# A change to a kernel

A Trainium2 kernel in raw Bass for eight cores. Each change is traced through the code before it is run; then its result is given, and at the end why.

## The inputs

From the reference program:

~~~python
D_MODEL = 1024
BATCH = 1
SEQ = 1024
DEPTH = 1
HEAD_DIM = 64
NSA_HEADS = 8
NSA_KV = 2
SWA_HEADS = 8
SWA_KV = 2
SWA_WINDOW = 128
NSA_CMP_LEN = 32
NSA_CMP_STRIDE = 16
NSA_CMP_HIDDEN = 4 * HEAD_DIM
NSA_SEL_LEN = 64
NSA_TOP_N = 16
NSA_WINDOW = 512
BLOCK_Q = 128
SEL_Q_BLOCK = 64
D_FF = 4 * D_MODEL
LN_EPS = 1e-5
NEG_INF = -1e30
FORCE_SCORE = 1e9
NSA_Q = NSA_HEADS * HEAD_DIM
NSA_KVW = NSA_KV * HEAD_DIM
SWA_Q = SWA_HEADS * HEAD_DIM
SWA_KVW = SWA_KV * HEAD_DIM
IN_SIZES = (NSA_Q, NSA_KVW, NSA_KVW, NSA_KVW, NSA_KVW, NSA_KVW, NSA_KVW, 3 * NSA_HEADS, SWA_Q, SWA_KVW, SWA_KVW, D_MODEL, D_MODEL)
IN_COLS = sum(IN_SIZES)
kernel_name = "nsa_swa_sink_hybrid_deepnorm"
_drawn_inputs = setup_inputs
def setup_inputs(seed: int = 0) -> dict:
    key = jax.random.key(seed)
    ks = jax.random.split(key, 18)
    beta = (8.0 * DEPTH) ** -0.25
    def nrm(k, shape, scale):
        return jax.random.normal(k, shape, jnp.float32) * scale
    return {
        "x": nrm(ks[0], (BATCH, SEQ, D_MODEL), 1.0),
        "w_in": nrm(ks[1], (DEPTH, D_MODEL, IN_COLS), D_MODEL ** -0.5),
        "cmp_pos_k": nrm(ks[2], (DEPTH, NSA_CMP_LEN, HEAD_DIM), 0.02),
        "cmp_w1_k": nrm(ks[3], (DEPTH, NSA_CMP_LEN, HEAD_DIM, NSA_CMP_HIDDEN), (NSA_CMP_LEN * HEAD_DIM) ** -0.5),
        "cmp_w2_k": nrm(ks[4], (DEPTH, NSA_CMP_HIDDEN, HEAD_DIM), NSA_CMP_HIDDEN ** -0.5),
        "cmp_pos_v": nrm(ks[5], (DEPTH, NSA_CMP_LEN, HEAD_DIM), 0.02),
        "cmp_w1_v": nrm(ks[6], (DEPTH, NSA_CMP_LEN, HEAD_DIM, NSA_CMP_HIDDEN), (NSA_CMP_LEN * HEAD_DIM) ** -0.5),
        "cmp_w2_v": nrm(ks[7], (DEPTH, NSA_CMP_HIDDEN, HEAD_DIM), NSA_CMP_HIDDEN ** -0.5),
        "sink_logits": nrm(ks[8], (DEPTH, SWA_HEADS), 0.5),
        "w_branch_a": nrm(ks[9], (DEPTH, NSA_Q, D_MODEL), beta * NSA_Q ** -0.5),
        "w_branch_b": nrm(ks[10], (DEPTH, SWA_Q, D_MODEL), beta * SWA_Q ** -0.5),
        "w_out": nrm(ks[11], (DEPTH, D_MODEL, D_MODEL), beta * D_MODEL ** -0.5),
        "ln1_g": 1.0 + nrm(ks[12], (DEPTH, D_MODEL), 0.02),
        "ln1_b": nrm(ks[13], (DEPTH, D_MODEL), 0.02),
        "w_up": nrm(ks[14], (DEPTH, D_MODEL, D_FF), D_MODEL ** -0.5),
        "w_down": nrm(ks[15], (DEPTH, D_FF, D_MODEL), beta * D_FF ** -0.5),
        "ln2_g": 1.0 + nrm(ks[16], (DEPTH, D_MODEL), 0.02),
        "ln2_b": nrm(ks[17], (DEPTH, D_MODEL), 0.02),
    }
def setup_inputs(seed=0):
    import zlib
    import numpy as np
    out = dict(_drawn_inputs(seed))
    spreads = {}
    factors = {'cmp_pos_k': 8.0,
     'cmp_w1_k': 8.0,
     'cmp_w2_k': 7.933,
     'cmp_pos_v': 8.0,
     'cmp_w1_v': 3.642,
     'sink_logits': 8.0,
     'ln1_g': 2.774,
     'ln2_g': 8.172,
     'ln2_b': 8.219,
     'ln1_b': 6.667}
    for name, (base, spread) in spreads.items():
        noise = np.random.default_rng([zlib.crc32(name.encode()), seed]).standard_normal(out[name].shape)
        drawn = base * np.exp(spread * noise) if base else spread * noise
        out[name] = __import__('jax').numpy.asarray(drawn.astype(out[name].dtype))
    for name, factor in factors.items():
        out[name] = (out[name] * factor).astype(out[name].dtype)
    return out
~~~

## The kernel

This version passes the check below. Parts that the changes do not touch are left out, as marked.

~~~python
from contextlib import ExitStack
import numpy as np
import concourse.bass as bass
from concourse import mybir
F32 = mybir.dt.float32
F32R = mybir.dt.float32r
ALU = mybir.AluOpType
ACT = mybir.ActivationFunctionType
CORES = 8
P = 128
SEQ = 1024
D_MODEL = 1024
HEAD_DIM = 64
HEADS = 8
KV = 2
R = HEADS // KV
CMP_LEN = 32
CMP_STRIDE = 16
CMP_HIDDEN = 4 * HEAD_DIM
# ... lines 20 to 25 left out
BRANCHES = 3
HALF = 512
KT = D_MODEL // P
KB = SEQ // P
OWN = SEQ - P
CB = SEQ // CMP_STRIDE
CT = CMP_LEN * HEAD_DIM // P
# ... lines 33 to 37 left out
HT = HALF // P
QUARTER = HALF // 2
QT = QUARTER // P
SUM_PARTS = [slice(0, HALF), slice(HALF, HALF + QUARTER), slice(HALF + QUARTER, D_MODEL)]
QUARTERS = [slice(q, q + QUARTER) for q in range(0, D_MODEL, QUARTER)]
X_PARTS = [(0, slice(0, HALF)), (0, slice(HALF, SEQ))] + [(k, slice(0, SEQ)) for k in range(1, KT)]
# ... lines 44 to 60 left out
UNITS = ([(f"kv{i}", 2, 2 * P) for i in range(KT // 2)] + [("kb", KT, P)]
# ... lines 62 to 69 left out
U = {name: n for n, (name, _, _) in enumerate(UNITS)}
INPUT_READ = U["ks"]
LATE = U["branch0"]
LAST = len(UNITS) - 1
QUERIES_AT = 194
# ... lines 75 to 82 stand in the diff
    for n in members:
        usable = [s for s, place in enumerate(places) if place[1] <= n <= place[2]]
        slot = min(usable, key=lambda s: (holder.get(s, -1), s))
        slots[n] = slot
        before[n] = holder.get(slot)
        uses[n] = count.get(slot, 0)
# ... lines 89 to 93 left out
RAW_SLOT, RAW_BEFORE, RAW_USE = ring(RAW_RING, range(len(UNITS)))
HI_SLOT, HI_BEFORE, _ = ring(HI_RING, SPLIT)
def attention_units():
    units, seg, block = [], 0, 0
    for kind, g in (("swa", 0), ("swa", 1), ("slc", 0), ("wc", 0), ("slc", 1), ("wc", 1)):
# ... lines 99 to 113 left out
T_BANKS = (4, 5)
OUT_BANK, GATE_BANK = 6, 7
# ... lines 116 to 123 stand in the diff
PARTS = [(u, r) for u in ATT for r in range(R)]
TURNED_BEFORE = [0, 0, 0, ATT[1]["block0"] + len(ATT[1]["blocks"])] + [u["block0"] + len(u["blocks"]) for u in ATT[2:4]]
def attention_order():
    keys = [sum(n for _, _, n, _ in u["row"]) for u, _ in PARTS]
    work = {"project_kw": [6.4], "project_ks": [5.2] * 2,
            "scores": [0.08 * (len(u["row"]) - 1) + 2 * (n + 64 * (len(u["row"]) - 1)) / 2400 for (u, _), n in zip(PARTS, keys)], "maxima": [0.1 * len(u["row"]) + n / 960 for (u, _), n in zip(PARTS, keys)],
            "exp": [0.28 * len(u["row"]) + n / 1200 for (u, _), n in zip(PARTS, keys)], "sums": [0.07] * len(PARTS),
            "scale": [0.18 * len(u["row"]) + n / 1000 for (u, _), n in zip(PARTS, keys)],
            "turn": [0.43] * BLOCKS, "high": [0.48] * BLOCKS, "low": [0.6] * BLOCKS, "weigh": [0.43] * BLOCKS,
            "out_part": [0.48] * len(STEP_END), "out": [0.7] * len(STEP_END),
            "o_high": [0.27] * len(STEP_END), "o_low": [0.34] * len(STEP_END),
# ... lines 135 to 141 stand in the diff
    engines = {"pe": ("project_kw", "project_ks", "gelu_turn", "compress", "turn", "weigh", "scores", "piece", "branch_b", "branch_a"),
# ... lines 143 to 149 stand in the diff
    def handover(producer, engine):
# ... lines 151 to 166 stand in the diff
        if kind in ("scores", "maxima", "exp", "sums", "scale"):
            u, r = PARTS[n]
            first_slc = u["number"] == KV
            return {"scores": {"maxima": n if n == KV * R else n - 1, "piece": HIDDEN_PIECES, "ks_low": 4 * KV if first_slc else 0,
# ... lines 171 to 173 left out
        if kind in ("turn", "high", "low", "weigh"):
# ... lines 175 to 179 left out
        gate = n - HIDDEN_PIECES
        return {"project_kw": lambda: {"piece": HIDDEN_PIECES, **split(U["kw"], 1)},
# ... lines 182 to 184 left out
                "ks_high": lambda: {"project_ks": n // (2 * KV) + 1},
                "ks_low": lambda: {"ks_high": 2 * KV * (n // (2 * KV) + 1)},
                "kw_high": lambda: {"project_kw": 1}, "kw_low": lambda: {"kw_high": 1},
                "hidden_out": lambda: {"piece": HIDDEN_PIECES}, "gelu_cube": lambda: {"hidden_out": 1},
                "gelu_tanh": lambda: {"gelu_cube": 1}, "gelu_end": lambda: {"gelu_tanh": 1},
# ... lines 190 to 201 stand in the diff
                "branch_a": lambda: {"branch_b": HEADS, "o_low": KV + 1, **split(U["branch2"], n)}}[kind]()
    ends = {kind: [] for kind in work}
    free = dict.fromkeys(engines, 0.0)
    order = {engine: [] for engine in engines}
    while any(len(ends[kind]) < len(work[kind]) for kind in work):
# ... lines 207 to 214 left out
        _, _, engine, kind, n, start = min(ready)
# ... lines 216 to 220 left out
def layer(nc, x_t, x_own, key_token, query_token, weights, cmp_w2, cmp_pos, sinks, ln, out):
    ctx = ExitStack()
    base = 16512
    def sb(name, at, shape, dt=F32):
        return nc.alloc_sbuf_tensor_at(name, shape, dt, offset=base + int(at * 1024))
    def sem(name):
        return ctx.enter_context(nc.semaphore(name))
# ... lines 228 to 233 left out
    gate = sb("gate", 0.65625, [P, BRANCHES * HEADS])
# ... lines 235 to 250 left out
    xl = sb("xl", 67, [P, KT, SEQ], F32R)
    xh = sb("xh", 99, [P, KT, SEQ], F32R)
# ... lines 253 to 272 left out
    v_all = sb("v_all", 169, [P, V_SLOT[KB], 2 * HEAD_DIM], F32R)
    k_hi["cmp"] = sb("k_hi_cmp", 184, [P, KV, CB], F32R)
# ... lines 275 to 280 stand in the diff
    g_u = sb("g_u", 161, [P, 2 * CMP_HIDDEN])
# ... lines 282 to 288 stand in the diff
    w2 = sb("w2", 206, [P, 2, 3 * HEAD_DIM])
    ln_rows = sb("ln_rows", 107, [P, 4, D_MODEL])
# ... lines 291 to 296 stand in the diff
    relu = [sb(f"relu{i}", (155, 149)[i], [P, HALF]) for i in range(2)]
    xres = sb("xres", 202, [P, D_MODEL])
    usq = [sb(f"usq{i}", 151 + 2 * i, [P, HALF]) for i in range(2)]
    u_hi = [sb(f"u_hi{i}", 157 + 4 * i, [P, HT, P], F32R) for i in range(2)]
    u_lo = [sb(f"u_lo{i}", 159 + 4 * i, [P, HT, P], F32R) for i in range(2)]
    ps = ctx.enter_context(nc.psum_tensor("ps", [P, 8, HALF], F32))
    def wide(bank):
        return ps[:, bank:bank + 2, :].rearrange("p a b -> p (a b)")
    KC_BANK, VC_BANK, KB_BANK, Q_BANK, HIDDEN_BANK = 0, 2, 4, (5, 6), 7
# ... lines 306 to 311 left out
    Y_BANK, MT_BANK = (0, 2), 4
    HT_BANK, UP_BANK, UT_BANK = (0, 1, 4, 5), (2, 3), (4, 5)
# ... lines 314 to 317 left out
    unit_done = sem("unit_done")
    x_loaded = [sem(f"x_loaded{part}") for part in range(len(X_PARTS))]
# ... lines 320 to 326 stand in the diff
    edge_ready = sem("edge_ready")
    pos_in = sem("pos_in")
# ... lines 329 to 336 left out
    t_swa_ready = sem("t_swa_ready")
    t_win_ready = sem("t_win_ready")
# ... lines 339 to 344 stand in the diff
    q_copied = [sem(f"q_copied_{m}") for m in MIXERS]
    q_turned = sem("q_turned")
# ... lines 347 to 379 left out
    sig_ready = sem("sig_ready")
    y_half_done = sem("y_half_done")
# ... lines 382 to 389 stand in the diff
    z_ready = sem("z_ready")
    stats_ready = sem("stats_ready")
# ... lines 392 to 407 left out
    def sum_part(i):
        return ps[:, SUM_BANK[i], 0:SUM_PARTS[i].stop - SUM_PARTS[i].start]
    def unit(buffers, slots, n):
        _, tiles, cols = UNITS[n]
        return buffers[slots[n]][:, 0:tiles * cols].rearrange("p (t c) -> p t c", t=tiles)
    def raw_of(n):
        return unit(w_raw, RAW_SLOT, n)
# ... lines 415 to 418 left out
    def hi_of(n):
        return unit(w_hi, HI_SLOT, n)
    def lo_of(n):
        return unit(w_lo, RAW_SLOT, n)
# ... lines 423 to 432 left out
    def value_block(u, i):
        what, b, _ = u["blocks"][i]
# ... lines 435 to 457 left out
    def _(sp):
        def load_unit(n):
            if RAW_BEFORE[n] is not None:
                sp.wait_ge(unit_done, RAW_BEFORE[n] + 1)
            elif n >= LATE:
                sp.wait_ge(row_max, SEGS)
                if RAW_RING[RAW_SLOT[n]][0] != QUERIES_AT:
# ... lines 465 to 485 stand in the diff
            sp.dma_start(out[:, cols], final[:, cols]).then_inc(stored, 16)
        sp.wait_ge(stored, 16 * len(SUM_PARTS))
    @block.gpsimd
    def _(pool):
# ... lines 490 to 497 left out
        pool.memset(eps[:, :], LN_EPS).then_inc(eps_ready, 1)
# ... lines 499 to 504 stand in the diff
        pool.wait_ge(key_in, 16)
        pool.tensor_scalar(t_slc[:, :], t_slc[:, :], query[:, :], -1.0, ALU.subtract, ALU.mult).then_inc(distance_step, 1)
        pool.wait_ge(distance_step, 1)
        pool.affine_select(out=t_slc[:, :], in_=t_slc[:, :], pattern=[[-1, SEQ]], compare_op=ALU.is_ge,
                           fill=MASKED, base=OWN, channel_multiplier=1).then_inc(t_slc_ready, 1)
# ... lines 510 to 513 left out
        pool.affine_select(out=t_cmp[:, :], in_=t_cmp[:, :], pattern=[[-CMP_STRIDE, CB]], compare_op=ALU.is_ge,
                           fill=MASKED, base=OWN - (CMP_LEN - 1), channel_multiplier=1).then_inc(t_cmp_ready, 1)
        pool.wait_ge(unit_done, U["cmp_w1_3"] + 1)
# ... lines 517 to 523 left out
        def scale(u, r):
# ... lines 525 to 532 left out
        for _, n in ORDER["pool"]:
            scale(*PARTS[n])
    @block.scalar
    def _(act):
        def split(n):
            for half in range(2):
                split_half(n, half)
        def split_half(n, half):
            act.wait_ge(w_loaded[RAW_SLOT[n]], 16 * (RAW_USE[n] + 1))
            done_before = HI_RING[HI_SLOT[n]][3]
            if HI_BEFORE[n] is not None:
                act.wait_ge(unit_done, HI_BEFORE[n] + 1)
            elif done_before:
                act.wait_ge(unit_done, done_before)
            tiles = halves_of(n)[half]
            act.activation(hi_of(n)[:, tiles], unit(w_raw, RAW_SLOT, n)[:, tiles], ACT.Copy).then_inc(w_hi_ready, 1)
        def keys_high(what, bank, copies=range(2 * KV), half=0):
            for copy in copies:
                g, to = divmod(copy, 2)
                rows = slice(g * HEAD_DIM, (g + 1) * HEAD_DIM)
                act.activation(keys_in(k_hi, what, slice(to * HEAD_DIM, (to + 1) * HEAD_DIM), g, half),
                               keys_out(what, bank, rows), ACT.Copy).then_inc(k_hi_ready[what], 1)
        def queries_high(m):
            act.wait_ge(q_turned, MIXERS.index(m) + 1)
            for head in range(HEADS):
                rows = slice((head % 2) * HEAD_DIM, (head % 2 + 1) * HEAD_DIM)
                act.activation(q_st[m][rows, head, :], ps[rows, QT_BANK[m], (head // 2) * P:(head // 2 + 1) * P],
                               ACT.Copy, scale=query_scale(m, head)).then_inc(q_hi_ready, 1)
        def values_high(group):
            if group < len(VALUES) - 1:
                act.wait_ge(v_done, group + 1)
            else:
# ... lines 565 to 570 stand in the diff
            act.wait_ge(x_loaded[part], 16)
            act.activation(xh[:, k, cols], x_raw[:, k, cols], ACT.Copy).then_inc(xh_ready, 1)
        for name in ("kb", "q0", "q1", "q2", "q3"):
            split(U[name])
# ... lines 575 to 591 stand in the diff
            values_high(group)
        def hidden_out():
            act.wait_ge(unit_done, U["cmp_w1_3"] + 1)
            act.activation(g_in[:, :], ps[:, HIDDEN_BANK, :], ACT.Copy).then_inc(hidden_copied, 1)
        def gelu_tanh():
            act.wait_ge(gelu_step, 3)
            act.activation(g_u[:, :], g_t[:, :], ACT.Tanh, scale=float(GELU_IN)).then_inc(tanh_done, 1)
        def gelu_turned():
            act.wait_ge(g_turn_done, 1)
            act.activation(g_turned[:, :, :, :], ps[:, GT_BANK, :].rearrange("p (a b c) -> p a b c", a=2, b=2),
                           ACT.Copy).then_inc(g_turned_ready, 1)
        def compressed_high():
            act.wait_ge(cmp_done, 1)
            act.activation(k_hi["cmp"][:, :, :], ps[:, CMP_BANK, 0:KV * CB].rearrange("p (g c) -> p g c", g=KV),
                           ACT.Copy).then_inc(cmp_hi_ready, 1)
            act.activation(v_cmp[:, :, 0:HEAD_DIM], cmp_values, ACT.Copy).then_inc(cmp_hi_ready, 1)
# ... lines 608 to 616 left out
        def turned_high(t, u, i):
# ... lines 618 to 621 left out
            act.activation(pt_hi[t % PT_RING][0:rows, :, :],
                           ps[0:rows, T_BANKS[t % 2], :].rearrange("p (r q) -> p r q", r=R),
                           ACT.Copy).then_inc(pt_hi_ready, 1)
        def output_part(step):
# ... lines 626 to 628 left out
            act.activation(o_part[:, :, :], ps[HEAD_DIM:P, OUT_BANK, :].rearrange("p (r q) -> p r q", r=R),
                           ACT.Copy).then_inc(o_part_ready, 1)
# ... lines 631 to 635 left out
        def gate_out(c):
# ... lines 637 to 640 left out
        for kind, n in ORDER["act"]:
# ... lines 642 to 651 left out
            elif kind == "ks_high":
# ... lines 653 to 655 left out
                else:
                    act.wait_ge(unit_done, U["ks"] + 1)
                keys_high("slc", KS_BANK + half, [copy], half)
            elif kind == "kw_high":
                act.wait_ge(unit_done, U["kw"] + 1)
# ... lines 661 to 676 left out
            else:
                split_half(*BESIDE[n])
        act.wait_ge(exp_warm, 1)
# ... lines 680 to 689 stand in the diff
            act.activation(rstd[:, n, 0:1], mean_var[:, n, 1:2], ACT.Sqrt, bias=eps[:, :]).then_inc(std_ready, 1)
        deviation(0)
        for q in range(len(QUARTERS)):
# ... lines 693 to 700 stand in the diff
                act.wait_ge(usq_ready, j - 1)
            act.activation(relu[j % 2][:, :], ps[:, UP_BANK[j % 2], :], ACT.Relu).then_inc(relu_ready, 1)
# ... lines 703 to 707 left out
        def hidden_high(j):
            act.wait_ge(u_turned, j + 1)
            if j >= 2:
                act.wait_ge(unit_done, U[f"down{2 * j - 3}"] + 1)
            act.activation(u_hi[j % 2][:, :, :], ps[:, UT_BANK[j % 2], :].rearrange("p (t q) -> p t q", t=HT),
                           ACT.Copy).then_inc(u_hi_ready, 1)
# ... lines 714 to 729 left out
    def _(dve):
        def split(n):
            for half in range(2):
                split_half(n, half)
        def split_half(n, half):
            dve.wait_ge(w_hi_ready, low_parts(n, half))
            tiles = halves_of(n)[half]
            dve.tensor_tensor(lo_of(n)[:, tiles], unit(w_raw, RAW_SLOT, n)[:, tiles], hi_of(n)[:, tiles],
                              ALU.subtract).then_inc(w_lo_ready, 1)
        def keys_low(what, bank, copies=range(2 * KV), half=0):
            dve.wait_ge(k_hi_ready[what], 2 * KV * (half + 1))
            for copy in copies:
                g, to = divmod(copy, 2)
                rows = slice(g * HEAD_DIM, (g + 1) * HEAD_DIM)
                dve.tensor_tensor(keys_in(k_lo, what, slice(to * HEAD_DIM, (to + 1) * HEAD_DIM), g, half),
                                  keys_out(what, bank, rows), keys_in(k_hi, what, rows, g, half),
                                  ALU.subtract).then_inc(k_lo_ready[what], 1)
        def queries_low(m):
            dve.wait_ge(q_hi_ready, HEADS * (MIXERS.index(m) + 1))
            for head in range(HEADS):
                rows = slice((head % 2) * HEAD_DIM, (head % 2 + 1) * HEAD_DIM)
                other = slice((1 - head % 2) * HEAD_DIM, (2 - head % 2) * HEAD_DIM)
                dve.scalar_tensor_tensor(out=q_st[m][other, head, :],
                                         in0=ps[rows, QT_BANK[m], (head // 2) * P:(head // 2 + 1) * P],
                                         scalar=query_scale(m, head), in1=q_st[m][rows, head, :],
                                         op0=ALU.mult, op1=ALU.subtract).then_inc(q_lo_ready, 1)
        def values_low(group):
            dve.wait_ge(v_hi_ready, group + 1)
            slots, found = value_slots(group)
            dve.tensor_tensor(v_all[:, slots, HEAD_DIM:2 * HEAD_DIM], found, v_all[:, slots, 0:HEAD_DIM],
                              ALU.subtract).then_inc(v_lo_ready, 1)
        def blocks(kind):
            dve.wait_ge(pos_in, 16)
            dve.wait_ge(edge_ready, kind + 1)
            for g in range(KV):
                for parity in range(2):
                    rows = slice(parity * HEAD_DIM, (parity + 1) * HEAD_DIM)
# ... lines 767 to 772 stand in the diff
                split(U["kv0"] + k // 2)
            dve.wait_ge(xh_ready, part + 1)
            dve.tensor_tensor(xl[:, k, cols], x_raw[:, k, cols], xh[:, k, cols], ALU.subtract).then_inc(xl_ready, 1)
        split(U["kb"])
# ... lines 777 to 780 left out
        for name in ("q0", "q1", "q2", "q3"):
            split(U[name])
# ... lines 783 to 795 stand in the diff
                          ALU.is_ge, ALU.mult).then_inc(absent_blocks, 1)
        dve.wait_ge(seen_ready, 1)
        dve.wait_ge(gate_ready, 1)
        cmp_gates = gate[:, :].rearrange("p (h b) -> p h b", b=BRANCHES)[:, :, 0]
# ... lines 800 to 812 left out
        def compressed_low():
            dve.wait_ge(cmp_hi_ready, 2)
            dve.tensor_tensor(k_lo["cmp"][:, :, :], ps[:, CMP_BANK, 0:KV * CB].rearrange("p (g c) -> p g c", g=KV),
                              k_hi["cmp"][:, :, :], ALU.subtract).then_inc(cmp_lo_ready, 1)
            dve.tensor_tensor(v_cmp[:, :, HEAD_DIM:2 * HEAD_DIM], cmp_values, v_cmp[:, :, 0:HEAD_DIM],
                              ALU.subtract).then_inc(cmp_lo_ready, 1)
        TABLE = {"swa": (t_swa, t_swa_ready), "slc": (t_slc, t_slc_ready), "win": (t_win, t_win_ready),
                 "cmp": (t_cmp, t_cmp_ready)}
        def maxima(u, r):
            if TURNED_BEFORE[u["number"]]:
                dve.wait_ge(probs_turned, TURNED_BEFORE[u["number"]])
            elif u["kind"] == "swa":
                dve.wait_ge(unit_done, U["cmp_w1_3"] + 1)
            else:
                dve.wait_ge(unit_done, INPUT_READ + 1)
            dve.wait_ge(scores_done, u["part0"] + r + 1)
            head = R * u["g"] + r
            for s, (what, _, keys, at) in enumerate(u["row"]):
# ... lines 831 to 835 left out
                dve.tensor_tensor_reduce(out=probs(u)[:, r, at:at + keys],
                                         in0=score_row(u["part0"] + r)[:, at + score_skip(u, what):at + score_skip(u, what) + keys],
                                         in1=table[:, :],
                                         scale=slope(u["mixer"], head),
# ... lines 840 to 866 left out
        for kind, n in ORDER["dve"]:
# ... lines 868 to 890 left out
        def branch_done(side, half):
            if half == 0:
                dve.wait_ge(y_half_done, side + 1)
            else:
                dve.wait_ge(unit_done, U["branch0"] + 2 * side + 2)
        dve.wait_ge(sig_ready, 1)
        for half, cols in enumerate(halves):
            branch_done(0, half)
            dve.tensor_tensor(side_b[:, cols], sig[:, cols], ps[:, Y_BANK[0] + half, :], ALU.mult).then_inc(gated, 1)
        def merge(half):
            dve.wait_ge(sig_ready, 2)
            branch_done(1, half)
            cols = halves[half]
            dve.tensor_tensor(merged[:, cols], sig[:, D_MODEL + half * HALF:D_MODEL + (half + 1) * HALF],
# ... lines 905 to 922 stand in the diff
                if i < len(SUM_PARTS) - 1:
                    dve.wait_ge(sum_part_done, (len(SUM_PARTS) - 1) * n + i + 1)
                else:
                    dve.wait_ge(unit_done, done_units)
                dve.scalar_tensor_tensor(out=dst[:, cols], in0=rest[:, cols], scalar=ALPHA, in1=sum_part(i),
                                         op0=ALU.mult, op1=ALU.add).then_inc(z_ready, 1)
                dve.wait_ge(z_ready, len(SUM_PARTS) * n + i + 1)
# ... lines 930 to 936 left out
        def centre(n, dst, cols):
            dve.scalar_tensor_tensor(out=dst[:, cols], in0=dst[:, cols], scalar=mean_var[:, n, 0:1],
                                     in1=ln_rows[:, 2 * n, cols], op0=ALU.subtract, op1=ALU.mult).then_inc(centred, 1)
# ... lines 940 to 947 left out
        def normed_low(q):
            dve.wait_ge(ht_hi_ready, q + 1)
            dve.tensor_tensor(turned_lo[:, q * QT:(q + 1) * QT, :],
                              ps[:, HT_BANK[q], 0:QUARTER].rearrange("p (t q) -> p t q", t=QT),
                              turned_hi[:, q * QT:(q + 1) * QT, :], ALU.subtract).then_inc(ht_lo_ready, 1)
# ... lines 953 to 962 left out
        def hidden_low(j):
# ... lines 964 to 970 stand in the diff
            split(U[f"down{2 * j}"])
            if j + 1 < FC:
                split(U[f"down{2 * j + 1}"])
            hidden_low(j)
            if j + 2 < FC:
                split(U[f"up{2 * j + 4}"])
# ... lines 977 to 986 left out
    def _(pe):
        def product(outs, stat_hi, stat_lo, moving_hi, moving_lo, first, last):
            for n, (stat, moving) in enumerate(((stat_hi, moving_hi), (stat_hi, moving_lo), (stat_lo, moving_hi))):
                for to, columns in zip(outs, range(len(outs))):
                    done = pe.matmul(to, stat, moving[columns], start=first and n == 0, stop=last and n == 2)
            return done
        def weights_ready(n, t):
            half, rest = divmod(t, UNITS[n][1] // 2)
            if rest == 0:
                pe.wait_ge(w_lo_ready, low_parts(n, half))
        def whole_ready(n):
            pe.wait_ge(w_loaded[RAW_SLOT[n]], 16 * (RAW_USE[n] + 1))
# ... lines 999 to 1006 left out
        for _ in range(8):
# ... lines 1008 to 1051 left out
        for group, (blocks, bank) in enumerate(VALUES):
# ... lines 1053 to 1086 left out
        def turn_gelu():
            pe.wait_ge(gelu_ready, 1)
            for kind in range(2):
                for f in range(2):
                    at = (2 * kind + f) * P
# ... lines 1092 to 1132 left out
        def turn_probs(t, u, i):
            what, _, at = u["blocks"][i]
# ... lines 1135 to 1159 left out
        def piece_of_unit(piece):
            n, quarter = PIECE_UNITS[piece // 4], piece % 4
            tiles = UNITS[n][1] // 4
            return n, range(quarter * tiles, (quarter + 1) * tiles)
        def hidden_piece(piece):
            n, tiles = piece_of_unit(piece)
            i = n - U["cmp_w1_0"]
# ... lines 1167 to 1178 stand in the diff
            c, k = divmod(piece - HIDDEN_PIECES, KT)
# ... lines 1180 to 1190 stand in the diff
            side = MIXERS.index(m)
            n, t = U["branch0"] + 2 * side + k // 2, k % 2
            if half == 0:
                if k % 2 == 0:
                    pe.wait_ge(o_lo_ready, KV * side + k // 2 + 1)
                weights_ready(n, t)
# ... lines 1197 to 1199 left out
            if half == 1 and t == 1:
                done.then_inc(unit_done, 1)
            elif half == 0 and k == HEADS // 2 - 1:
                done.then_inc(y_half_done, 1)
        for kind, n in ORDER["pe"]:
# ... lines 1205 to 1229 left out
        def turn_merged(half):
# ... lines 1231 to 1233 left out
            for j in range(HT):
                at = half * HALF + j * P
# ... lines 1236 to 1238 left out
        for half in range(2):
# ... lines 1240 to 1246 left out
        def wide_product(k, parts, stat_hi, stat_lo, n, t, first, last):
            weights_ready(n, t)
            return product([sum_part(i) for i in parts], stat_hi[:, k, :], stat_lo[:, k, :],
                           [hi_of(n)[:, t, SUM_PARTS[i]] for i in parts], [lo_of(n)[:, t, SUM_PARTS[i]] for i in parts],
                           first, last)
        def parts_apart(stat_hi, stat_lo, n0, first_k, last_k):
            for i in range(len(SUM_PARTS)):
                for k in range(first_k, last_k):
                    n, t = n0 + (k - first_k) // 2, (k - first_k) % 2
                    done = wide_product(k, (i,), stat_hi, stat_lo, n, t, False, k == last_k - 1)
                    if i == len(SUM_PARTS) - 1 and t == 1:
# ... lines 1258 to 1274 stand in the diff
                at = QUARTERS[q].start + j * P
# ... lines 1276 to 1283 stand in the diff
            if j < 2:
                pe.wait_ge(gated, 4)
            else:
                pe.wait_ge(relu_ready, j - 1)
            for k in range(KT):
# ... lines 1289 to 1296 left out
                if t == KT // 2 - 1:
                    done.then_inc(unit_done, 1)
# ... lines 1299 to 1309 left out
        def down(j):
            pe.wait_ge(u_lo_ready, j + 1)
            if j == 0:
                pe.wait_ge(z_ready, len(SUM_PARTS))
# ... lines 1314 to 1316 left out
            for f in range(HT):
                n, t = U[f"down{2 * j + f // 2}"], f % 2
                done = wide_product(f, range(len(SUM_PARTS)), u_hi[j % 2], u_lo[j % 2], n, t, j == 0 and f == 0, False)
                if t == 1:
                    done.then_inc(unit_done, 1)
# ... lines 1322 to 1329 left out
def weight_units(w_in, cmp_w1_k, cmp_w1_v, w_branch_a, w_branch_b, w_out, w_up, w_down):
# ... lines 1331 to 1341 left out
    for name, count, cols in UNITS:
# ... lines 1343 to 1345 left out
        kind = name.rstrip("0123456789")
# ... lines 1347 to 1353 left out
        elif kind in ("out", "down"):
            found.append(tiles(w_out if kind == "out" else w_down, i * count * P, count, 0, cols))
        else:
            w, parts = sources[kind]
# ... lines 1358 to 1390 left out
~~~

## The check

Each version is built for the chip and then run in the instruction-level simulator with its race detector on. The run must end, and the outputs must be finite and agree with the reference within bounds. A version can fail by a data race, a semaphore race, a deadlock, NaN or inf, wrong values, a read of memory that it has not written, or a refusal by the build. The simulator fills memory that was never written with NaN and refuses most reads of bytes that still belong to an earlier tile.

## Change 1, to the kernel above

~~~diff
--- before.py
+++ after.py
@@ -75,8 +75,8 @@
 RAW_RING = ([(3 + 8 * i, 0, LAST) for i in range(5)] + [(67, INPUT_READ + 6, LAST), (QUERIES_AT, LATE + 3, LAST)]
             + [(at, LATE + 7, LAST) for at in (75, 83, 91, 99, 131, 177)])
 HI_RING = ([(43 + 8 * i, 0, LAST, 0) for i in range(3)] + [(169 + 8 * i, 0, U["q3"], 0) for i in range(2)]
-           + [(186, LATE + 2, LAST, LATE)] + [(at, U["out2"], LAST, U["out0"]) for at in (123, 139)])
-WHOLE = [n for n, (name, _, _) in enumerate(UNITS) if name.startswith(("cmp_w1", "gate"))]
+           + [(186, LATE + 2, LAST, LATE)] + [(at, U["up0"], LAST, U["out0"]) for at in (123, 139)])
+WHOLE = [n for n, (name, _, _) in enumerate(UNITS) if name.startswith("out")]
 SPLIT = [n for n in range(len(UNITS)) if n not in WHOLE]
 def ring(places, members):
     slots, before, uses, holder, count = {}, {}, {}, {}, {}
@@ -116,8 +116,8 @@
 PIECE_UNITS = [n for n, (name, _, _) in enumerate(UNITS) if name.startswith(("cmp_w1", "gate"))]
 PIECES = 4 * len(PIECE_UNITS)
 HIDDEN_PIECES = 4 * 4
-BESIDE = [(n, half) for n in SPLIT if U["kw"] <= n < U["out2"] for half in range(2)]
-LOADS = list(range(U["gate0"], U["out2"]))
+SPLIT0 = U["cmp_w1_1"]
+BESIDE = [(n, half) for n in SPLIT if SPLIT0 <= n < U["out0"] for half in range(2)]
 CLOSING = {u["block0"] + len(u["blocks"]) - 1: u for u in ATT if u["closes"]}
 FIRST_A = 2
 STEP_END = sorted(CLOSING)
@@ -135,7 +135,7 @@
             "ks_high": [0.48] * 4 * KV, "ks_low": [0.6] * 4 * KV, "kw_high": [1.3], "kw_low": [1.6],
             "hidden_out": [0.48], "gelu_cube": [1.7], "gelu_tanh": [0.5], "gelu_end": [1.1], "gelu_turn": [0.43], "exp_table": [1.4], "sigmoid": [2.3, 0.95],
             "gelu_turned": [0.48], "compress": [0.9], "cmp_high": [0.32], "cmp_low": [0.4],
-            "piece": [0.87] * PIECES, "load": [3.0] * len(LOADS), "gate_out": [0.48] * 4,
+            "piece": [0.64] * PIECES, "gate_out": [0.48] * 4,
             "split_high": [UNITS[n][1] * UNITS[n][2] / 2150 for n, _ in BESIDE],
             "split_low": [UNITS[n][1] * UNITS[n][2] / 1800 for n, _ in BESIDE],
             "branch_b": [0.64] * HEADS, "branch_a": [0.64] * FIRST_A}
@@ -143,7 +143,7 @@
                "act": ("out_part", "o_high", "hidden_out", "gelu_tanh", "gelu_turned", "cmp_high", "ks_high", "kw_high",
                        "high", "exp", "gate_out", "exp_table", "sigmoid", "split_high"),
                "dve": ("out", "o_low", "gelu_cube", "gelu_end", "cmp_low", "kw_low", "low", "sums", "maxima", "ks_low",
-                       "split_low"), "pool": ("scale",), "dma": ("load",)}
+                       "split_low"), "pool": ("scale",)}
     eager = {"split_high": -0.3, "split_low": -0.3, "piece": -0.1, "branch_b": -0.1, "branch_a": -0.1,
              "project_kw": -0.2, "project_ks": -0.2}
     engine_of = {kind: engine for engine, kinds in engines.items() for kind in kinds}
@@ -151,16 +151,12 @@
         return 0.2 if "pe" in (engine_of[producer], engine) else 0.14
     def unit_end(n, slot):
         if n is None:
-            return {"piece": PIECES} if slot is not None and HI_RING[slot][3] else {}
+            return {"piece": PIECES} if HI_RING[slot][3] else {}
         if n < U["cmp_w1_0"]:
             return {}
         if n in (U["kw"], U["ks"]):
             return {"project_kw": 1} if n == U["kw"] else {"project_ks": 2}
-        if n >= U["branch2"]:
-            return {"branch_a": FIRST_A}
         return {"piece": 4 * (PIECE_UNITS.index(n) + 1)} if n in PIECE_UNITS else {"branch_b": HEADS}
-    def loaded(n):
-        return {"load": LOADS.index(n) + 1} if n in LOADS else {}
     def split(n, half):
         return {"split_low": sum(part <= (n, half) for part in BESIDE)}
     def needs(kind, n):
@@ -190,12 +186,11 @@
                 "gelu_turn": lambda: {"gelu_end": 1}, "gelu_turned": lambda: {"gelu_turn": 1},
                 "compress": lambda: {"gelu_turned": 1}, "cmp_high": lambda: {"compress": 1},
                 "cmp_low": lambda: {"cmp_high": 1},
-                "piece": lambda: {"project_ks": 2 * (gate >= 0), **loaded(PIECE_UNITS[n // 4]),
+                "piece": lambda: {"project_ks": 2 * (gate >= 0), **split(PIECE_UNITS[n // 4], n % 4 // 2),
                                   "hidden_out": gate >= 0, "gate_out": max(0, gate) // KT},
                 "exp_table": lambda: {"gelu_tanh": 1}, "sigmoid": lambda: {"exp": len(PARTS), "gate_out": 2 * (n + 1)},
                 "gate_out": lambda: {"piece": HIDDEN_PIECES + KT * (n + 1), "compress": 1},
-                "load": lambda: {**unit_end(RAW_BEFORE[LOADS[n]], None), **({"project_ks": 2} if RAW_BEFORE[LOADS[n]] is None else {})},
-                "split_high": lambda: {**unit_end(HI_BEFORE[BESIDE[n][0]], HI_SLOT[BESIDE[n][0]]), **loaded(BESIDE[n][0])},
+                "split_high": lambda: unit_end(HI_BEFORE[BESIDE[n][0]], HI_SLOT[BESIDE[n][0]]),
                 "split_low": lambda: {"split_high": n + 1},
                 "branch_b": lambda: {"piece": PIECES, "maxima": len(PARTS), "o_low": n % (HEADS // 2) // 2 + 1,
                                      **split(U["branch0"] + n % (HEADS // 2) // 2, n % 2)},
@@ -275,6 +270,8 @@
     k_lo["cmp"] = sb("k_lo_cmp", 184.5, [P, KV, CB], F32R)
     v_cmp = sb("v_cmp", 185, [CB, KV, 2 * HEAD_DIM], F32R)
     cx_raw = [sb(f"cx_raw{i}", 131 + 8 * i, [P, CT, KV * CB]) for i in range(2)]
+    cx_lo = [sb(f"cx_lo{i}", 131 + 8 * i, [P, CT, KV * CB], F32R) for i in range(2)]
+    cx_hi = [sb(f"cx_hi{i}", 147 + 8 * i, [P, CT, KV * CB], F32R) for i in range(2)]
     vt_rows = sb("vt_rows", 163, [P, TURNED_TOKENS])
     g_in = sb("g_in", 157, [P, 2 * CMP_HIDDEN])
     g_t = sb("g_t", 159, [P, 2 * CMP_HIDDEN])
@@ -282,7 +279,8 @@
     g_out = sb("g_out", 163, [P, 2 * CMP_HIDDEN])
     g_turned = sb("g_turned", 157, [P, 2, 2, P])
     sig = sb("sig", 157, [P, 2 * D_MODEL])
-    xo = sb("xo", 186, [P, KT, P])
+    xoh = sb("xoh", 186, [P, KT, P], F32R)
+    xol = sb("xol", 190, [P, KT, P], F32R)
     q_st = {m: sb(f"q_st_{m}", QUERIES_AT + 4 * i, [P, HEADS, P], F32R) for i, m in enumerate(MIXERS)}
     q_rows = sb("q_rows", 202, [P, 2, HALF])
     t_slc = sb("t_slc", 202, [P, SEQ])
@@ -291,6 +289,7 @@
     merged = sb("merged", 147, [P, D_MODEL])
     final = sb("final", 147, [P, D_MODEL])
     side_b = sb("side_b", 151, [P, D_MODEL])
+    turned = sb("turned", 165, [P, KT, P])
     turned_hi = sb("turned_hi", 165, [P, KT, P], F32R)
     turned_lo = sb("turned_lo", 169, [P, KT, P], F32R)
     h = sb("h", 173, [P, D_MODEL])
@@ -320,7 +319,7 @@
     idle_ready = sem("idle_ready")
     xh_ready = sem("xh_ready")
     xl_ready = sem("xl_ready")
-    xo_in = sem("xo_in")
+    own_copied = sem("own_copied")
     ident_step = sem("ident_step")
     ident_ready = sem("ident_ready")
     eps_ready = sem("eps_ready")
@@ -339,6 +338,8 @@
     absent_blocks = sem("absent_blocks")
     t_cmp_ready = sem("t_cmp_ready")
     cx_ready = sem("cx_ready")
+    cx_hi_ready = sem("cx_hi_ready")
+    cx_lo_ready = sem("cx_lo_ready")
     selected_half_done = sem("selected_half_done")
     k_hi_ready = {what: sem(f"k_hi_ready_{what}") for what in KEYS}
     k_lo_ready = {what: sem(f"k_lo_ready_{what}") for what in KEYS}
@@ -382,8 +383,7 @@
     gated = sem("gated")
     merged_ready = sem("merged_ready")
     merged_turned = sem("merged_turned")
-    mt_hi_ready = sem("mt_hi_ready")
-    mt_lo_ready = sem("mt_lo_ready")
+    mt_ready = sem("mt_ready")
     sum_part_done = sem("sum_part_done")
     xres_in = sem("xres_in")
     ln_in = [sem(f"ln_in{i}") for i in range(2)]
@@ -465,21 +465,20 @@
                     sp.wait_ge(values_done, BLOCKS)
             elif n > INPUT_READ:
                 sp.wait_ge(unit_done, INPUT_READ + 1)
+                sp.wait_ge(own_copied, 2)
             sp.dma_start(unit(w_raw, RAW_SLOT, n), weights[n]).then_inc(w_loaded[RAW_SLOT[n]], 16)
         for part, (k, cols) in enumerate(X_PARTS):
             if part == 0 or (k % 2 == 0 and k > 0):
                 load_unit(U["kv0"] + k // 2)
             sp.dma_start(x_raw[:, k, cols], x_t[k][:, cols]).then_inc(x_loaded[part], 16)
-        load_unit(U["kb"])
-        sp.dma_start(xo[:, :, :], x_t[:, :, OWN:SEQ].rearrange("k p s -> p k s")).then_inc(xo_in, 16)
-        for n in range(U["q0"], U["out2"]):
+        for n in range(U["kb"], U["up0"]):
             load_unit(n)
         sp.wait_ge(row_max, SEGS)
         sp.dma_start(xres[:, :], x_own).then_inc(xres_in, 16)
         sp.wait_ge(probs_turned, ATT[5]["block0"])
         for i in range(4):
             sp.dma_start(ln_rows[:, i, :], ln[i].partition_broadcast(P)).then_inc(ln_in[i // 2], 16)
-        for n in range(U["out2"], len(UNITS)):
+        for n in range(U["up0"], len(UNITS)):
             load_unit(n)
         for part, cols in enumerate(SUM_PARTS):
             sp.wait_ge(shifted, len(QUARTERS) + part + 1)
@@ -499,6 +498,9 @@
         for kind in range(2):
             blocks = cx_raw[kind][:, :, :].rearrange("p t (g c) -> p t g c", g=KV)
             pool.memset(blocks[:, :, :, CB - 1:CB], 0.0).then_inc(edge_ready, 1)
+        pool.wait_ge(xl_ready, len(X_PARTS))
+        pool.tensor_copy(xoh[:, :, :], xh[:, :, OWN:SEQ]).then_inc(own_copied, 1)
+        pool.tensor_copy(xol[:, :, :], xl[:, :, OWN:SEQ]).then_inc(own_copied, 1)
         pool.wait_ge(q_turned, 2)
         pool.dma_start(t_slc[:, :], key_token.partition_broadcast(P)).then_inc(key_in, 16)
         pool.wait_ge(query_in, 16)
@@ -565,6 +567,9 @@
                 act.wait_ge(unit_done, U["v1"] + 1)
             slots, found = value_slots(group)
             act.activation(v_all[:, slots, 0:HEAD_DIM], found, ACT.Copy).then_inc(v_hi_ready, 1)
+        def blocks_high(kind):
+            act.wait_ge(cx_ready, 2 * KV * (kind + 1))
+            act.activation(cx_hi[kind][:, :, :], cx_raw[kind][:, :, :], ACT.Copy).then_inc(cx_hi_ready, 1)
         for part, (k, cols) in enumerate(X_PARTS):
             if part == 0 or (k % 2 == 0 and k > 0):
                 split(U["kv0"] + k // 2)
@@ -575,17 +580,21 @@
         act.wait_ge(unit_done, U["kb"] + 1)
         keys_high("swa", KB_BANK)
         split(U["v0"])
-        split(U["v1"])
         act.wait_ge(unit_done, U["q1"] + 1)
         act.activation(q_rows[:, 0, :], ps[:, Q_BANK[0], :], ACT.Copy).then_inc(q_copied[0], 1)
+        split(U["v1"])
         act.wait_ge(unit_done, U["q3"] + 1)
         act.activation(q_rows[:, 1, :], ps[:, Q_BANK[1], :], ACT.Copy).then_inc(q_copied[1], 1)
+        blocks_high(0)
+        split(U["cmp_w1_0"])
         act.wait_ge(vt_done, 1)
         act.activation(vt_rows[:, :], ps[:, VT_BANK, 0:TURNED_TOKENS], ACT.Copy).then_inc(vt_copied, 1)
         queries_high("swa")
         for group in range(len(VALUES)):
             if group == 3:
                 queries_high("nsa")
+            if group == 1:
+                blocks_high(1)
             if group == len(VALUES) - 1:
                 act.wait_ge(unit_done, U["v1"] + 1)
                 act.activation(gate[:, :], ps[:, VALUES[group][1], 3 * KVW:VALUE_COLS], ACT.Sigmoid).then_inc(gate_ready, 1)
@@ -680,10 +689,9 @@
         act.activation(warm[:, :], eps[:, :], ACT.Sqrt).then_inc(sqrt_warm, 1)
         for half in range(2):
             act.wait_ge(merged_turned, half + 1)
-            act.activation(turned_hi[:, half * HT:(half + 1) * HT, :],
-                           ps[:, MT_BANK + half, :].rearrange("p (t q) -> p t q", t=HT), ACT.Copy).then_inc(mt_hi_ready, 1)
-            split(U[f"out{half + 2}"])
-        for name in ("up0", "up1", "up2"):
+            act.activation(turned[:, half * HT:(half + 1) * HT, :],
+                           ps[:, MT_BANK + half, :].rearrange("p (t q) -> p t q", t=HT), ACT.Copy).then_inc(mt_ready, 1)
+        for name in ("up0", "up1", "up2", "up3"):
             split(U[name])
         def deviation(n):
             act.wait_ge(var_ready, n + 1)
@@ -693,8 +701,6 @@
             act.wait_ge(h_turned, q + 1)
             act.activation(turned_hi[:, q * QT:(q + 1) * QT, :],
                            ps[:, HT_BANK[q], 0:QUARTER].rearrange("p (t q) -> p t q", t=QT), ACT.Copy).then_inc(ht_hi_ready, 1)
-            if q >= 2:
-                split_half(U["up3"], q - 2)
         def relu_out(j):
             act.wait_ge(unit_done, U[f"up{2 * j + 1}"] + 1)
             if j >= 2:
@@ -767,6 +773,10 @@
                     dve.tensor_tensor(cx_raw[kind][rows, :, g * CB:(g + 1) * CB - 1], block_tokens(kind, g, parity),
                                       pos_t[rows, kind, :].unsqueeze(2).to_broadcast([HEAD_DIM, CT, CB - 1]),
                                       ALU.add).then_inc(cx_ready, 1)
+        def blocks_low(kind):
+            dve.wait_ge(cx_hi_ready, kind + 1)
+            dve.tensor_tensor(cx_lo[kind][:, :, :], cx_raw[kind][:, :, :], cx_hi[kind][:, :, :],
+                              ALU.subtract).then_inc(cx_lo_ready, 1)
         dve.memset(idle[:, :], 0.0).then_inc(idle_ready, 1)
         for part, (k, cols) in enumerate(X_PARTS):
             if part == 0 or (k % 2 == 0 and k > 0):
@@ -783,13 +793,17 @@
         dve.wait_ge(unit_done, U["kb"])
         blocks(0)
         split(U["v0"])
+        keys_low("swa", KB_BANK)
         split(U["v1"])
-        keys_low("swa", KB_BANK)
         blocks(1)
+        blocks_low(0)
+        split(U["cmp_w1_0"])
         queries_low("swa")
         for group in range(len(VALUES)):
             if group == 3:
                 queries_low("nsa")
+            if group == 1:
+                blocks_low(1)
             values_low(group)
         dve.wait_ge(t_slc_ready, 1)
         dve.tensor_scalar(t_cmp[:, :], t_slc[:, :].rearrange("p (c t) -> p c t", t=CMP_STRIDE)[:, :, 0], MASKED / 2, MASKED,
@@ -905,18 +919,9 @@
                               ps[:, Y_BANK[1] + half, :], ALU.mult).then_inc(gated, 1)
             dve.wait_ge(gated, 2 + half + 1)
             dve.tensor_tensor(merged[:, cols], merged[:, cols], side_b[:, cols], ALU.add).then_inc(merged_ready, 1)
-        def merged_low(half):
-            dve.wait_ge(mt_hi_ready, half + 1)
-            dve.tensor_tensor(turned_lo[:, half * HT:(half + 1) * HT, :],
-                              ps[:, MT_BANK + half, :].rearrange("p (t q) -> p t q", t=HT),
-                              turned_hi[:, half * HT:(half + 1) * HT, :], ALU.subtract).then_inc(mt_lo_ready, 1)
-        merge(0)
-        merged_low(0)
-        split_half(U["out2"], 0)
-        merge(1)
-        split_half(U["out2"], 1)
-        merged_low(1)
-        for name in ("out3", "up0", "up1"):
+        for half in range(2):
+            merge(half)
+        for name in ("up0", "up1", "up2"):
             split(U[name])
         def moments(n, rest, done_units, dst):
             for i, cols in enumerate(SUM_PARTS):
@@ -964,7 +969,6 @@
             dve.wait_ge(u_hi_ready, j + 1)
             dve.tensor_tensor(u_lo[j % 2][:, :, :], ps[:, UT_BANK[j % 2], :].rearrange("p (t q) -> p t q", t=HT),
                               u_hi[j % 2][:, :, :], ALU.subtract).then_inc(u_lo_ready, 1)
-        split(U["up2"])
         for j in range(FC):
             if j + 1 < FC:
                 split(U[f"up{2 * j + 3}"])
@@ -1167,12 +1171,12 @@
             kind = i // 2
             if piece == 0:
                 pe.wait_ge(q_lo_ready, 2 * HEADS)
-            pe.wait_ge(cx_ready, 2 * KV * (kind + 1))
-            whole_ready(n)
+            pe.wait_ge(cx_lo_ready, kind + 1)
             for tt in tiles:
+                weights_ready(n, tt)
                 t = (i % 2) * CT // 2 + tt
-                done = pe.matmul(ps[:, HIDDEN_BANK, kind * CMP_HIDDEN:(kind + 1) * CMP_HIDDEN], cx_raw[kind][:, t, :],
-                                 raw_of(n)[:, tt, :], start=t == 0, stop=t == CT - 1)
+                done = product([ps[:, HIDDEN_BANK, kind * CMP_HIDDEN:(kind + 1) * CMP_HIDDEN]], cx_hi[kind][:, t, :],
+                               cx_lo[kind][:, t, :], [hi_of(n)[:, tt, :]], [lo_of(n)[:, tt, :]], t == 0, t == CT - 1)
                 if tt == UNITS[n][1] - 1:
                     done.then_inc(unit_done, 1)
         def gate_piece(piece):
@@ -1180,11 +1184,12 @@
             n, (t,) = piece_of_unit(piece)
             if c == 0 and k == 0:
                 pe.wait_ge(hidden_copied, 1)
-                pe.wait_ge(xo_in, 16)
-            whole_ready(n)
+                pe.wait_ge(own_copied, 2)
+            weights_ready(n, t)
             if k == 0 and c:
                 pe.wait_ge(gate_copied, c)
-            done = pe.matmul(ps[:, GATE_BANK, :], xo[:, k, :], raw_of(n)[:, t, :], start=k == 0, stop=k == KT - 1)
+            done = product([ps[:, GATE_BANK, :]], xoh[:, k, :], xol[:, k, :], [hi_of(n)[:, t, :]], [lo_of(n)[:, t, :]],
+                           k == 0, k == KT - 1)
             if t == KT // 2 - 1:
                 done.then_inc(unit_done, 1)
         def branch_product(m, half, k):
@@ -1258,17 +1263,28 @@
                         done.then_inc(unit_done, 1)
                 if i < len(SUM_PARTS) - 1:
                     done.then_inc(sum_part_done, 1)
+        def out_product(k, parts):
+            n, t = U["out0"] + k // 2, k % 2
+            whole_ready(n)
+            for i in parts:
+                done = pe.matmul(sum_part(i), turned[:, k, :], raw_of(n)[:, t, SUM_PARTS[i]], start=k == 0, stop=k == KT - 1)
+            return done
         for k in range(HT):
-            n, t = U["out0"] + k // 2, k % 2
             if k == 0:
-                pe.wait_ge(mt_lo_ready, 1)
-            done = wide_product(k, range(len(SUM_PARTS)), turned_hi, turned_lo, n, t, k == 0, False)
-            if t == 1:
+                pe.wait_ge(mt_ready, 1)
+            done = out_product(k, range(len(SUM_PARTS)))
+            if k % 2 == 1:
                 done.then_inc(unit_done, 1)
             if k == 1:
                 turn_merged(1)
-        pe.wait_ge(mt_lo_ready, 2)
-        parts_apart(turned_hi, turned_lo, U["out2"], HT, KT)
+        pe.wait_ge(mt_ready, 2)
+        for i in range(len(SUM_PARTS)):
+            for k in range(HT, KT):
+                done = out_product(k, (i,))
+                if i == len(SUM_PARTS) - 1 and k % 2 == 1:
+                    done.then_inc(unit_done, 1)
+            if i < len(SUM_PARTS) - 1:
+                done.then_inc(sum_part_done, 1)
         def turn_normed(q):
             pe.wait_ge(shifted, q + 1)
             for j in range(QT):
@@ -1276,8 +1292,8 @@
                 done = pe.transpose(ps[:, HT_BANK[q], j * P:(j + 1) * P], h[:, at:at + P], ident[:, :])
             done.then_inc(h_turned, 1)
         pe.wait_ge(gated, 4)
-        for _ in range(10):
-            pe.matmul(ps[:, UP_BANK[1], :], turned_hi[:, 0, :], turned_hi[:, 0:HT, :].rearrange("p t q -> p (t q)"),
+        for _ in range(3):
+            pe.matmul(ps[:, UP_BANK[1], :], turned[:, 0, :], turned[:, 0:HT, :].rearrange("p t q -> p (t q)"),
                       start=True, stop=True)
         turn_normed(0)
         def up(j):
~~~

### Trace

1. Hunks in order.
- `HI_RING`: the slots at 123 and 139 open at `up0`. `WHOLE` becomes the out units, so `SPLIT` gains cmp_w1 and gate.
- `SPLIT0`, `BESIDE`, the piece cost, `unit_end`, `loaded`, `load`: the order model.
- Buffers: `cx_lo` over `cx_raw` (131, 139), `cx_hi` (147, 155), `xoh`/`xol` (186, 190) replace `xo`, `turned` over `turned_hi` (165).
- Semaphores: `own_copied`, `cx_hi_ready`, `cx_lo_ready`, `mt_ready` in; `xo_in`, `mt_hi_ready`, `mt_lo_ready` out.
- SP: an `own_copied` wait; out2/out3 load before xres and ln.
- Pool: two copies. ACT/DVE: block splits, a cmp_w1_0 split, reordered v1, up2 and up3 splits.
- PE: three-term cmp and gate products, single fp32 out product, three warm-up matmuls.

2. Unit numbering. `gate_piece` has c in 0..3 and k in 0..7 with four tiles a unit, so there are eight gate units. The numbering that fits `unit_end` is kv 0-3, kb 4, q 5-8, v 9-10, cmp_w1 11-14, kw 15, ks 16, gate 17-24, branch 25-28, out 29-32, up0 33. The list itself is left out.

3. HI ring. 0-4 take slots 0-4; 5-8 take 0-3; v0 takes 0 (before 5), v1 takes 1 (before 6), cmp_w1_0 takes 2 (before q2). Then 12→0, 13→1, 14→2, kw→0, ks→1, gate0→2 (before 14), gate1→0 (before kw), up to gate7→0. branch0→1, branch1→2, branch2→186, branch3→0 (before 24). up0→123, up1→139, up2→1 (before 25), up3→2 (before 26). Afterwards six slots rotate. Each reuse waits `unit_done` of the previous holder, and none waits on a later unit.

4. Does the slot at 186 overwrite `xoh`/`xol` (186 to 194)? Its first write waits `done_before` = LATE = 25, when every gate unit is done. It closes on `act.wait_ge(unit_done, done_before)`. `v_cmp` ends at 186 and `q_st` starts at 194, so the new pair fits between them. Whether an unprinted buffer lives at 190 cannot be seen.

5. Split order. ACT goes v0, v1, cmp_w1_0, then `BESIDE` from cmp_w1_1. DVE goes v0, v1, cmp_w1_0, then the same. `keys_low` moving between v0 and v1 uses another semaphore. `BESIDE` ends before out0; both engines then continue with up0, up1, up2, up3. ACT does up3 earlier than DVE, but the sequence is the same, so a count in `low_parts` by `SPLIT` order holds. The body of `low_parts` is left out.

6. Can a split wait on a raw load that the model no longer sees? RAW reuse distance is 5 up to gate4 and HI distance is 3: gate0 has raw before 12, HI before 14; gate6 (23) raw before 17, HI before 20. For branch3 the raw slot at 194 waits `row_max` SEGS, which its `split_high` entry does not mention. The old `load` entry did not contain it either (`project_ks` 2 only). Now its split_high also needs gate7's pieces, a later condition than the old HI holder ks. If ACT placed that split ahead of an exp that the maxima need, there would be a cycle. The computed order cannot be derived, since lines of the scheduler are left out; this stays a residual risk.

7. Early cycle check. ACT: v0, q1 wait, q copy, v1 (needs q1 done), q3 wait, `blocks_high(0)` (needs `cx_ready` 4), split 11, `vt_done`. DVE: `blocks(0)`, v0, `keys_low`, v1, `blocks(1)`, `blocks_low(0)` (needs `cx_hi_ready` 1), split 11, `queries_low`. q3 needs only q splits, earlier on both. Raw load 11 waits unit 6. `blocks_high(1)` needs `cx_ready` 8, which DVE gives before its first wait on `cx_hi_ready`. No cycle in the printed lines.

8. Block memory. `cx_raw` is 16*128*4 = 8 KiB, so `cx_hi` covers 147 to 163 and ends where `vt_rows` starts. `g_in`, `g_t` and `g_u` (157 to 163) overlap `cx_hi[1]`; `hidden_out` waits `unit_done` cmp_w1_3 + 1, after PE's last read. The zero edge column is written by Pool, and DVE waited `edge_ready` before the `cx_ready` that ACT waits. `cx_lo` is written in place with identical access and fp32 layout, after ACT's read, by `dve.wait_ge(cx_hi_ready, kind + 1)`. The region was the x staging area if `x_raw` sits there; its last DVE reads precede `cx_ready` in the queue.

9. Pool copies. Both sources are complete at `xl_ready` 9, since DVE waits `xh_ready` for each part. They touch SBUF only, which GpSimd may access. The load at 67, over `xl`, waits `own_copied` 2; PE waits it before the first gate product. A DVE write of slc probabilities over `xl`/`xh`, if they lie there, comes after `t_slc_ready`, incremented by a later Pool instruction. The Trainium skill calls the Pool queue per-core FIFO but says consecutive Pool instructions do not order different cores; here each core finishes its copy share before its share of the later instruction, and completion joins all cores. That closes it.

10. cmp and gate products. For cmp, `weights_ready` waits at tt = 0 and 4; for gate at t = 0 and 2. The bank's `start` is set only at n == 0 of the first tile. Kind 1 clears bits in bank 7 after kind 0 is finished; data stays, as the Trainium skill's PSUM page states for `first_mm`.

11. Out product. k = 0..3 run all parts, with `start` only at k == 0, each part beginning at column 0 of its own `SUM_BANK` entry. Units 29 and 30 increment at k = 1, 3; 31 and 32 at i = 2, k = 5, 7. `sum_part_done` gets two increments, matching `moments`. Operands are `turned` and `raw_of`, and no split overwrites the out units. `mt_ready` 1 follows PE's turn, which needs `merged_ready`, so DVE's reads in merge(0) are finished as before. A separate `mt_lo_ready` wait is no longer needed.

12. `turned` against `turned_hi`: ACT rewrites 165 only after `h_turned`, which PE signals after the out products and the three warm-ups; MATMULs complete in order. The warm-up reads written bytes and puts 512 columns in bank 3, after `gated` 4.

13. SP. out2 takes the raw slot of gate7, out3 the new slot at 75, which waits `row_max` and `values_done`. xres and ln now queue behind that; their readers come after the merge, and nothing needed for `values_done` reads them. up0 at 83 follows. ln_rows at 107 to 123 stays clear of the HI slot at 123. No cycle.

14. Forecast. The riskiest new access is Pool's read of `xl`, which the raw load at 67 later overwrites; `sp.wait_ge(own_copied, 2)` closes it. Remaining doubts are the static order around branch3 (deadlock) and unprinted buffers near 190. Every printed hand-over has its wait, and a pass is expected.

Verdict before the run: it passes the check (chance of passing: 83 in 100).

### Result

The version passed the check. It also gave the right result on a Trainium2 chip.

## Why change 1 passed

A near version read memory that it had not written, or went out of bounds:

~~~text
RuntimeError: Attempt to read data for sbuf tensor turned_hi_158 (id: 115) accessed memory that's potentially conflicting with
  - turned_157 (line 220, 
~~~

From that version to this one:

~~~diff
--- before.py
+++ after.py
@@ -1293,6 +1293,6 @@
             done.then_inc(h_turned, 1)
         pe.wait_ge(gated, 4)
-        for _ in range(10):
-            pe.matmul(ps[:, UP_BANK[1], :], turned_hi[:, 0, :], turned_hi[:, 0:HT, :].rearrange("p t q -> p (t q)"),
+        for _ in range(3):
+            pe.matmul(ps[:, UP_BANK[1], :], turned[:, 0, :], turned[:, 0:HT, :].rearrange("p t q -> p (t q)"),
                       start=True, stop=True)
         turn_normed(0)
~~~

The easiest place to break was the two names over one region. `turned` and `turned_hi` both start at 165, and each is 4096 bytes per partition. In the earlier kernel ACT filled `turned_hi` from `merged_turned`, so ten warm-up matmuls on it read their own tile. Change 1 makes ACT fill `turned` instead; `turned_hi` is first written only after `h_turned`, which PE signals after the warm-up. The near version kept `turned_hi[:, 0, :]` and `turned_hi[:, 0:HT, :]` as operands. Its message names that pair: a read for `turned_hi` met bytes still belonging to `turned`. This version reads `turned[:, 0, :]` and `turned[:, 0:HT, :]`, bytes whose arrival PE has already awaited through `mt_ready`.

The deciding rule comes from the message and the stated check: in most reads, these warm-up matmuls' included, bytes must be read under the tile that last wrote them. The trip count, ten or three, does not matter to it. ACT's later overwrite is held by `act.wait_ge(h_turned, q + 1)`; the Trainium skill's TensorE page says MATMULs complete in order, so the warm-up reads are over by then.

No printed line reads the warm-up product; that a later `up` restarts `UP_BANK[1]` is inferred, since its matmul lines are left out. The near version on a chip: not run.

The trace in hindsight. Step 12 decided it: it covers `turned` against `turned_hi` and says the "warm-up reads written bytes". The result settles the doubts for this version: the static order around branch3 in step 6 gave no deadlock, and no unprinted buffer near 190 (step 4) broke it. Steps 2, 4, 5, 6, 8 and 9 rested in part on left-out lines: the `UNITS` list, buffers near 190, `low_parts`, the scheduler, and the places of `x_raw` and the slc probabilities. Step 14 ranked Pool's read of `xl` as riskiest, while the near version broke at the warm-up.

To carry over. When a change moves the producer of a region to a new name that aliases the old one, check every remaining reader of the old name, discarded warm-up matmuls included, for a write under that same name before it.
